# A change to a kernel

A Trainium2 kernel in raw Bass. Each change is traced through the code before it is run; then its result is given, and at the end why.

## The inputs

From the reference program:

~~~python
D_MODEL = 1024
BATCH = 1
SEQ = 256
DEPTH = 2
GRID_W = 64
CTX_LEN = 256
N_MIXERS = 3
N_MOD = 9
D_FF = 2816
MACARON_W = 0.5
NORM_EPS = 1e-6
NEG_INF = -1e9
DA_HEADS = 8
DA_HEAD_DIM = 64
DA_Q_BLOCK = 128
ROPE_BASE = 10000.0
ROPE_PAIRS = DA_HEAD_DIM // 4
NA_HEADS = 16
NA_HEAD_DIM = D_MODEL // NA_HEADS
NA_ROWS = 8
NA_COLS = 16
RW_HEAD = 64
RW_HEADS = D_MODEL // RW_HEAD
RW_DECAY_LORA = 64
RW_AAA_LORA = 64
RW_GATE_LORA = 160
RW_LN_EPS = 64e-5
HEAD_DIM = 64
N_EVEN = (DEPTH + 1) // 2
N_ODD = DEPTH // 2
D_FF_2 = ((8 * D_MODEL // 3 + 255) // 256) * 256
POOL_WINDOWS = (2, 4, 8, 16)
POOL_GROUPS = len(POOL_WINDOWS)
POOL_WIDTH = D_MODEL // 4
POOL_GC = POOL_WIDTH // POOL_GROUPS
ATTN_Q_HEADS = (3 * D_MODEL // 4) // HEAD_DIM
ATTN_KV_HEADS = ATTN_Q_HEADS // 3
GQA_GROUP = ATTN_Q_HEADS // ATTN_KV_HEADS
WINDOW = 128
ATTN_BLOCK = 128
ROPE_THETA = 10000.0
EVEN_IN = POOL_WIDTH + (ATTN_Q_HEADS + 2 * ATTN_KV_HEADS) * HEAD_DIM
CONV_CH = D_MODEL // 2
def setup_inputs(seed=0):
    out = dict(first_inputs(seed))
    for name, value in second_inputs(seed + 1).items():
        if name != "x":
            out[name + "_2"] = value
    return out
def setup_inputs(seed=0):
    import zlib
    import numpy as np
    out = dict(_drawn_inputs(seed))
    spreads = {}
    factors = {'na_rpb': 4.749,
     'ev_sink_2': 8.0,
     'cv_dw_b_2': 7.066,
     'cv_ln_g_2': 4.908,
     'cv_ln_b_2': 28.35,
     'ssm_conv_b_2': 3.985,
     'ssm_D_2': 6.189,
     'ssm_norm_w_2': 5.143}
    for name, (base, spread) in spreads.items():
        noise = np.random.default_rng([zlib.crc32(name.encode()), seed]).standard_normal(out[name].shape)
        drawn = base * np.exp(spread * noise) if base else spread * noise
        out[name] = jnp.asarray(drawn.astype(out[name].dtype))
    for name, factor in factors.items():
        out[name] = (out[name] * factor).astype(out[name].dtype)
    return out
~~~

## The kernel

This version passes the check below. Parts that the changes do not touch are left out, as marked.

~~~python
from contextlib import ExitStack
import numpy as np
import concourse.bass as bass
from concourse import mybir
F32 = mybir.dt.float32
F32R = mybir.dt.float32r
BF16 = mybir.dt.bfloat16
ACT = mybir.ActivationFunctionType
ALU = mybir.AluOpType
AX_X = mybir.AxisListType.X
P = 128
D = 1024
KT = D // P
SEQ = 256
BOTH = 2 * SEQ
DFF = 2816
FT = DFF // P
NF = FT // 2
EPS = 1e-6
HD = 64
CHUNK = 2 * P
COLS = KT * CHUNK
N_MOD = 9
GRID_W = 64
NA_H, NA_WIN = 16, 16
EV_QH = 12
CONV_K = 31
SSM_H, SSM_G = 16, 4
XBC = 2048
NEG = -1e9
FAR = -1e30
RING = 3
LEAD = 2
ADA_RING = 3
HOLD = 2, 3
EV_HEADS = [0, 3, 1, 4, 2, 5, 6, 9, 7, 10, 8, 11]
def param_columns():
    sizes = [("gain", 12 * KT), ("ada_b", 2 * N_MOD * KT),
             ("lam", 4 * HD), ("subln", 1), ("sink", EV_QH), ("pool_scale", 2), ("dw_w", 4 * CONV_K),
             ("dw_b", 4), ("ln_g", 4), ("ln_b", 4), ("cw", 16 * 4), ("cb", 16), ("a_log", 2 * SSM_H),
             ("dt_bias", 2 * SSM_H), ("skip", KT), ("ssm_norm", KT)]
    at, out = 0, {}
    for name, n in sizes:
        out[name] = (at, n)
# ... lines 45 to 51 stand in the diff
def ffn_of(s):
    return s // 3 * 2 + (s % 3 == 2)
def weight_plan():
    plan = []
    def ffn(s, c):
        plan.append((f"in{s}{'xc'[c]}", "w_ffn_in", ffn_of(s) * 2 * NF, 2 * NF, COLS))
        plan.append((f"out{s}{'xc'[c]}", "w_ffn_out", ffn_of(s) * NF, NF, COLS))
    ffn(0, 0)
    ffn(0, 1)
    plan.append(("v1x", "w_mix", 8, 4, COLS))
    plan.append(("qk1", "w_mix", 0, 8, COLS))
    plan.append(("v1c", "w_mix", 8, 4, COLS))
    plan.append(("out1x", "w_mix_out", 0, 4, COLS))
    plan.append(("out1c", "w_mix_out", 0, 4, COLS))
    for s in (2, 3):
        ffn(s, 0)
        ffn(s, 1)
    plan.append(("v4x", "w_mix", 20, 4, COLS))
    plan.append(("k4", "w_mix", 16, 4, COLS))
    plan.append(("v4c", "w_mix", 20, 4, COLS))
    plan.append(("q4", "w_mix", 12, 4, COLS))
    plan.append(("out4x", "w_mix_out", 4, 4, COLS))
    ffn(5, 0)
    ffn(6, 0)
    plan.append(("in7", "w_mix", 24, 6, COLS))
    plan.append(("out7x", "w_mix_out", 8, 4, COLS))
    ffn(8, 0)
    ffn(9, 0)
    plan.append(("in10", "w_mix", 30, 4, COLS))
    plan.append(("dt10", "w_dt", 0, 1, KT * 2 * SSM_H))
    plan.append(("in10b", "w_mix", 34, 12, COLS))
    plan.append(("out10x", "w_mix_out", 12, 6, COLS))
    ffn(11, 0)
    return plan
def ada_units(layer, m, conds):
    return [(layer, m, kt, conds) for kt in range(KT)]
def ada_plan(first):
    tiles, units = [], []
    for m in (2, 3, 4, 5, 6, 7):
        units += [[u] for u in ada_units(0, m, (0, 1))]
    spots = [first["in0x"] + 2 * f for f in range(6, NF)] + [first["out0x"] + j for j in range(NF)]
    spots += [first["in0c"] + 2 * f for f in range(NF)] + [first["out0c"] + j for j in range(NF - 1)]
    spots += [first["v1x"] + 3] + [first["qk1"] + j for j in (0, 1, 2, 2, 3, 4, 5, 5, 6, 7)]
    assert len(units) == len(spots), (len(units), len(spots))
    tiles += [(g, *u) for g, us in zip(spots, units) for u in us]
    units = [[u] for u in ada_units(0, 8, (0, 1))]
    for m in range(5):
        units += [[u] for u in ada_units(1, m, (0, 1))]
    for m in (5, 6, 7, 8):
        only_x = ada_units(1, m, (0,))
        units += [only_x[2 * n:2 * n + 2] for n in range(4)]
    spots = []
    for s in (2, 3):
        for c in "xc":
            spots += [first[f"in{s}{c}"] + 2 * f for f in range(1, NF)]
            spots += [first[f"out{s}{c}"] + j for j in range(NF) if j not in (1, 2, 4, 6)]
    assert len(units) <= len(spots), (len(units), len(spots))
    tiles += [(g, *u) for g, us in zip(spots, units) for u in us]
    return tiles
def build_program(nc, t, out):
    plan = weight_plan()
    slot_cols, first, count_of, source = [], {}, {}, []
    for name, src, row, n, cols in plan:
        first[name], count_of[name] = len(slot_cols), n
        slot_cols += [cols] * n
        order = [0, 2, 4, 1, 3, 5] + list(range(6, n)) if name == "in0x" else range(n)
        source += [(src, row + j) for j in order]
    n_slots = len(slot_cols)
    columns, n_columns = param_columns()
    ada = ada_plan(first)
    ada_done, ada_at = {}, {}
    for n, (g, layer, m, kt, conds) in enumerate(ada):
        ada_at.setdefault(g, []).append(n)
        ada_done[layer, m, conds] = n + 1
    first_after_da = next(n for n, a in enumerate(ada) if a[0] > first["in2x"])
    with ExitStack() as ctx:
        top = [(nc.sbuf_base + 31) // 32 * 32]
        def place(name, shape, dt, offset=None):
            item = 2 if dt == BF16 else 4
            size = (int(np.prod(shape[1:])) * item + 31) // 32 * 32
# ... lines 132 to 203 left out
        ada_used = sem("ada_used")
# ... lines 205 to 243 left out
        def load_table(func):
            n = chain["table"]
            chain["table"] += 1
            nc.scalar.activation(table_out[:, n:n + 1], eps_col, func)
# ... lines 248 to 259 left out
                await_rest(sp, g - RING)
            n = slot_cols[g]
            src, row = source[g]
            sp.dma_start(raw[:, g % RING, 0:n], t[src][row]).then_inc(raw_landed[g % RING], 16)
        def await_rest(eng, g):
            eng.wait_ge(w_lo_ready, g + 1)
        made = {"high": 0, "rest": 0}
        def highs(upto):
            while made["high"] <= min(upto, n_slots - 1):
                make_high(made["high"])
                made["high"] += 1
        def make_high(g):
            act = nc.scalar
            act.wait_ge(raw_landed[g % RING], 16 * (g // RING + 1))
            if g in lead_of:
                name = next(m for m, _, _, n, _ in plan if m.startswith("out") and first[m] + n == g - lead_of[g])
                act.wait_ge(w_used, first[name])
            elif ring_pos[g] >= RING:
                act.wait_ge(w_used, in_ring[ring_pos[g] - RING] + 1)
            n = slot_cols[g]
            act.activation(w_high(g)[:, 0:n], raw[:, g % RING, 0:n], ACT.Copy).then_inc(w_hi_ready, 1)
        def rests(upto):
            while made["rest"] <= min(upto, n_slots - 1):
                make_rest(made["rest"])
                made["rest"] += 1
        def make_rest(g):
            nc.vector.wait_ge(w_hi_ready, g + 1)
            n = slot_cols[g]
            nc.vector.tensor_tensor(w_rest(g)[:, 0:n], raw[:, g % RING, 0:n], w_high(g)[:, 0:n].bitcast(F32),
                                    ALU.subtract).then_inc(w_lo_ready, 1)
        def split_upto(s, c, j):
            name = f"out{s}{'xc'[c]}"
            n, g = count_of[name], first[name] + j + LEAD
            if s >= 4:
                g = min(g + (j >= n - 3), first[name] + n + 1)
            return g
        def await_high(eng, g):
            eng.wait_ge(w_hi_ready, g + 1)
        def two(ps, hi_a, hi_b, lo_a, first_):
            nc.tensor.matmul(ps, hi_a, hi_b, start=first_, stop=False)
            nc.tensor.matmul(ps, lo_a, hi_b, start=False, stop=False)
        def three(ps, hi_a, hi_b, lo_a, lo_b, first_, last_):
            nc.tensor.matmul(ps, hi_a, hi_b, start=first_, stop=False)
            nc.tensor.matmul(ps, hi_a, lo_b, start=False, stop=False)
            return nc.tensor.matmul(ps, lo_a, hi_b, start=False, stop=last_)
        pre_mods = [(0, 1, (1,)), (0, 0, (1,)), (0, 3, (0, 1)), (0, 4, (0, 1)), (0, 6, (0, 1)),
                    (0, 7, (0, 1)), (1, 0, (0, 1)), (1, 1, (0, 1)), (1, 3, (0, 1)), (1, 4, (0, 1)), (1, 6, (0,)),
                    (1, 7, (0,))]
        post_mods = [(0, 2, (0, 1)), (0, 5, (0, 1)), (0, 8, (0, 1)), (1, 2, (0, 1)), (1, 5, (0,)), (1, 8, (0,))]
        def sums_to(n):
            return 4 * len(FIRST_PAIRS) + sum(len(a[4]) for a in ada[:n + 1])
        def ada_slot(n):
            return (n + 2) % ADA_RING
        def load_first(sp, q):
            m, kt = FIRST_PAIRS[q]
            sp.dma_start(first_tiles[q][:], t["w_ada"][m * KT + kt:m * KT + kt + 2].rearrange("a p d -> p a d"))\
                .then_inc(first_landed[q], 16)
        def sum_first(tile, c, n):
            dve = nc.vector
            q, i = tile // 2, tile % 2
            m, kt = FIRST_PAIRS[q]
            dve.wait_ge(first_landed[q], 16)
            terms = first_terms if c == 0 and n % 2 else ada_terms
            if c and n:
                dve.wait_ge(ada_used, n)
            elif n >= 2:
                dve.wait_ge(ada_used, n - 1)
            dve.tensor_tensor_reduce(terms[:], first_tiles[q][:, i], cond[:, c], 1.0, 0.0, ALU.mult, ALU.add,
                                     mod_sum[:, m, c, kt + i:kt + i + 1]).then_inc(ada_used, 1)
        def take_first(half):
            dve = nc.vector
            kts = slice(4 * half, 4 * half + 4)
            dve.wait_ge(ada_used, 8 * half + 8)
            dve.tensor_tensor(B[:, 0, 0, kts], mod_sum[:, 0, 0, kts], pcol("ada_b", 4 * half, 4 * half + 4), ALU.add)
            link(dve, dve.tensor_tensor(mod_sum[:, 1, 0, kts], mod_sum[:, 1, 0, kts],
                                        pcol("ada_b", KT + 4 * half, KT + 4 * half + 4), ALU.add))
            dve.scalar_tensor_tensor(A[:, 0, 0, kts], mod_sum[:, 1, 0, kts], 1.0,
                                     pcol("gain", 4 * half, 4 * half + 4), ALU.add, ALU.mult)\
                .then_inc(first_mod_ready, 1)
        def sums_of_ctx(f):
# ... lines 340 to 345 stand in the diff
        def load_ada(sp, n):
            _, layer, m, kt, _ = ada[n]
            if n >= ADA_RING:
                sp.wait_ge(ada_used, sums_to(n - ADA_RING))
            elif n:
                sp.wait_ge(ada_used, 2 * len(FIRST_PAIRS) + n)
            sp.dma_start(ada_w[:, ada_slot(n)], t["w_ada"][(layer * N_MOD + m) * KT + kt])\
                .then_inc(ada_landed[n % ADA_RING], 16)
        def sum_ada(n):
            dve = nc.vector
            _, layer, m, kt, conds = ada[n]
            dve.wait_ge(ada_landed[n % ADA_RING], 16 * (n // ADA_RING + 1))
            if n == first_after_da:
                dve.wait_ge(cond_ready, 3)
            before = sums_to(n - 1)
            for i, c in enumerate(conds):
                if before + i:
                    dve.wait_ge(ada_used, before + i)
                dve.tensor_tensor_reduce(ada_terms[:], ada_w[:, ada_slot(n)], cond[:, c], 1.0, 0.0, ALU.mult,
                                         ALU.add, mod_sum[:, layer * N_MOD + m, c, kt:kt + 1]).then_inc(ada_used, 1)
            if kt == KT - 1:
                take_mod(layer, m, conds, n)
        def take_mod(layer, m, conds, n):
            dve = nc.vector
            lm, s = layer * N_MOD + m, 3 * layer + m // 3
            dve.wait_ge(ada_used, sums_to(n))
            bias = pcol("ada_b", lm * KT, (lm + 1) * KT)
            gain = pcol("gain", (2 * s + (m % 3 == 2)) * KT, (2 * s + 1 + (m % 3 == 2)) * KT)
            for c in conds:
                dst = B[:, s, c] if m % 3 == 0 else mod_sum[:, lm, c]
                ins = dve.tensor_tensor(dst, mod_sum[:, lm, c], bias, ALU.add)
            if m % 3:
                link(dve, ins)
                for c in conds:
                    if m % 3 == 1:
                        ins = dve.scalar_tensor_tensor(A[:, s, c], mod_sum[:, lm, c], 1.0, gain, ALU.add, ALU.mult)
                    else:
                        ins = dve.scalar_tensor_tensor(G[:, s, c], mod_sum[:, lm, c], 0.5 if s % 3 != 1 else 1.0,
                                                       gain, ALU.mult, ALU.mult)
            ins.then_inc(post_mod_ready if m % 3 == 2 else pre_mod_ready, 1)
        def await_pre_mod(eng, s, c):
            layer, m = s // 3, 3 * (s % 3)
            eng.wait_ge(pre_mod_ready, 1 + max(n for n, (l, k, cs) in enumerate(pre_mods)
                                               if l == layer and k in (m, m + 1) and c in cs))
        stored = []
        def store_post_mod(sp, s):
            layer, m = s // 3, 3 * (s % 3) + 2
            n = [(l, k) for l, k, _ in post_mods].index((layer, m))
            sp.wait_ge(post_mod_ready, n + 1)
            for c in post_mods[n][2]:
                stored.append((s, c))
                sp.dma_start(t["post_mod"][2 * s + c].rearrange("(k p) -> p k", p=P), G[:, s, c],
                             allow_slow_non_contiguous=True)\
                    .then_inc(post_mod_stored, 16)
        def load_post_gain(sp, s, c):
            p = PASSES.index((s, c))
            if p:
                sp.wait_ge(y_taken, 4 * p)
            if s < 6:
                sp.wait_ge(post_mod_stored, 16 * len(stored))
                row = t["post_mod"][2 * s + c]
            else:
                row = t["gain2"][2 * (s - 6) + 1]
            sp.dma_start(post_gain[:], row.partition_broadcast(P)).then_inc(post_gain_landed, 16)
        def load_pre_gain(sp, s):
            if s > 6:
                sp.wait_ge(xn_ready, 4 * PRES.index((s, 0)))
            sp.dma_start(pre_gain[:], t["gain2"][2 * (s - 6)].partition_broadcast(P)).then_inc(pre_gain_landed, 16)
        def y_pair(s, c, tt):
            if exposed(s) and s in FFNS and not behind_ffn(s):
                return banks[:, 1:4:2] if tt else pairs[2]
            return pairs[{(0, 0): [3, 1], (0, 1): [3, 1], (1, 0): [0, 1], (4, 0): [0, 1], (6, 0): [2, 1], (7, 0): [0, 1],
                          (9, 0): [2, 1]}.get((s, c), [3, 2])[tt]]
        def u_pair(s, c, tt):
            if s >= 5:
                return pairs[[3, 2][tt]]
            return pairs[[3, 2][tt]] if (s, c) in ((0, 0), (1, 1), (4, 1)) else pairs[0]
        def await_y(eng, s, c, tt):
            if tt == 0:
                eng.wait_ge(y_first_done, PASSES.index((s, c)) + 1)
# ... lines 426 to 787 left out
        def silu_both(s, c, f):
            act = nc.scalar
            act.wait_ge(in_summed, sums_before(s, c, f) + 1)
            act.activation(fa[:, f % 2], fa[:, f % 2], ACT.Silu).then_inc(silu_done, 2)
# ... lines 792 to 812 left out
        def silu_act(s, c, f, tt):
# ... lines 814 to 821 left out
            act.activation(fa[:, f % 2, tt], bank[gate_in(s, c, f, tt)][:, 0:SEQ], ACT.Silu).then_inc(silu_done, 1)
# ... lines 823 to 831 left out
        def ghi_act(s, c, f):
            act = nc.scalar
            n = gates_before(s, c) // 2 + f
            to = ghi[:, 2 * f:2 * f + 2]
            if by_token(s, c, f):
                act.wait_ge(gate_turned, turns_before(s, c, f) + 1)
                act.activation(to.rearrange("p a n -> p (a n)"), gate_bank(s, c, f), ACT.Copy).then_inc(ghi_done, 1)
            else:
                act.wait_ge(gate_done, 2 * n + 2)
                act.activation(to, gt[:, f % 2], ACT.Copy).then_inc(ghi_done, 1)
        def glo_dve(s, c, f):
            dve = nc.vector
            n = gates_before(s, c) // 2 + f
            dve.wait_ge(ghi_done, n + 1)
            whole = gate_bank(s, c, f) if by_token(s, c, f) else gt[:, f % 2].rearrange("p a n -> p (a n)")
            dve.tensor_tensor(glo[:, 2 * f:2 * f + 2].rearrange("p a n -> p (a n)"), whole,
                              ghi[:, 2 * f:2 * f + 2].rearrange("p a n -> p (a n)").bitcast(F32), ALU.subtract)\
                .then_inc(glo_done, 1)
        def out_pe(s, c, acts_hi, acts_lo, ready=None, after=None, between=None):
            pe = nc.tensor
            name = f"out{s}{'xc'[c]}"
            g0, n = first[name], count_of[name]
            def slot(j, tt):
                g = g0 + j
                await_high(pe, g)
                for kk in range(2):
                    k = 2 * j + kk
                    if ready:
                        ready(k, tt)
                    for half in range(2):
                        w = slice(kk * D + half * 512, kk * D + (half + 1) * 512)
                        two(y_pair(s, c, tt)[:, half], acts_hi(k, tt), w_high(g)[:, w], acts_lo(k, tt), k == 0)
                await_rest(pe, g)
                for kk in range(2):
                    k = 2 * j + kk
                    for half in range(2):
                        w = slice(kk * D + half * 512, kk * D + (half + 1) * 512)
                        ins = pe.matmul(y_pair(s, c, tt)[:, half], acts_hi(k, tt), w_rest(g)[:, w], start=False,
                                        stop=k == 2 * n - 1)
                if tt == 1:
                    ins.then_inc(w_used, 1)
                elif j == n - 1:
                    ins.then_inc(y_first_done, 1)
            hold = HOLD[s >= 4]
            for j in range(n - hold):
                slot(j, 0)
                slot(j, 1)
                if after:
                    after(j)
            for tt in range(2):
                for j in range(n - hold, n):
                    slot(j, tt)
                if between and tt == 0:
                    between()
            if after:
                after(n - 1)
        def ffn_out_pe(s, c):
            pe = nc.tensor
            b0 = gates_before(s, c)
            def ready(k, tt):
                if k == 0 and tt == 0:
                    p = PASSES.index((s, c))
                    if p and not exposed(s):
                        pe.wait_ge(y_taken, 4 * p)
                    pe.wait_ge(gate_done, b0 + 2 * NF - 2)
                if k == 0 and tt == 1 and by_token(s, c, NF - 1):
                    pe.wait_ge(gate_done, b0 + 2 * NF)
                if k % 2 == 0 and tt == 0:
                    pe.wait_ge(glo_done, b0 // 2 + k // 2 + 1)
            def after(j):
                if j == 0 and by_token(s, c, NF - 1):
                    turn_gate(s, c, NF - 1)
                if not exposed(s):
                    o = starts_beside(s, c)
                    if j == 2:
                        pe.wait_ge(gate_done, b0 + 2 * NF)
                        turn_pe(*o, 0)
                    if j == 6:
                        await_u(pe, *o, 0)
                        turn_pe(*o, 1)
# ... lines 912 to 919 stand in the diff
            highs(6)
            silu_act(0, 0, 1, 0)
            silu_act(0, 0, 1, 1)
            ghi_act(0, 0, 0)
            highs(7)
            silu_act(0, 0, 2, 0)
            silu_act(0, 0, 2, 1)
            ghi_act(0, 0, 1)
# ... lines 928 to 945 stand in the diff
            g0, g1 = first[f"in{s}{'xc'[c]}"], first[f"out{s}{'xc'[c]}"]
            if (s, c) == (0, 0):
                first_gates_act()
            for f in range(3 if (s, c) == (0, 0) else 0, NF):
                highs(g0 + 2 * f + LEAD)
                if f == 0:
                    if not exposed(s):
                        post_squares(*ends_beside(s, c), 1)
                        highs(g0 + 1 + LEAD)
                        post_take_root(*ends_beside(s, c), 1)
                        load_table(ACT.Silu)
                    if (s, c) == (2, 0):
                        silu_cond(0, 2)
                        silu_cond(1, 2)
                if f and not (exposed(s) and f == 1):
                    ghi_act(s, c, f - 1)
                highs(g0 + 2 * f + 1 + LEAD)
                gates_act(s, c, f)
                if exposed(s) and f == 1:
                    ghi_act(s, c, 0)
            for j in range(NF):
                if j == NF - 1 and s < 4:
                    post_squares(s, c, 0)
                highs(split_upto(s, c, j))
                if j == NF - 1 and s < 4:
                    post_take_root(s, c, 0)
                if j == 0:
                    ghi_act(s, c, NF - 1)
                    load_table(ACT.Sqrt)
                if not exposed(s):
                    o = starts_beside(s, c)
                    if j == 1:
                        stat_act(*o, 0)
                    if j == 2:
                        part_act(*o, 0)
                    if j == 4:
                        stat_act(*o, 1)
                    if j == 6:
                        part_act(*o, 1)
        def sums_at(g):
            for n in ada_at.get(g, []):
                sum_ada(n)
        def ffn_dve(s, c):
            g0, g1 = first[f"in{s}{'xc'[c]}"], first[f"out{s}{'xc'[c]}"]
            if (s, c) == (0, 0):
                first_gates_dve()
            for f in range(3 if (s, c) == (0, 0) else 0, NF):
                if f == 0 and not exposed(s):
                    post_scales(*ends_beside(s, c), 1)
                rests(g0 + 2 * f + LEAD)
                if f == 0 and not exposed(s):
                    post_add(*ends_beside(s, c), 1)
                sums_at(g0 + 2 * f)
                if (s, c) == (0, 0) and f < len(FIRST_CTX):
                    sums_of_ctx(f)
                if f and not (exposed(s) and f == 1):
                    glo_dve(s, c, f - 1)
                rests(g0 + 2 * f + 1 + LEAD)
                gates_dve(s, c, f)
                if exposed(s) and f == 1:
                    glo_dve(s, c, 0)
            for j in range(NF):
                if j == NF - 1 and s < 4:
                    post_scales(s, c, 0)
                    post_add(s, c, 0)
                rests(split_upto(s, c, j))
                if j == 0:
                    glo_dve(s, c, NF - 1)
                if not exposed(s):
                    o = starts_beside(s, c)
                    if j == 1:
                        stat_dve(*o, 0)
                    if j == 2:
                        part_dve(*o, 0)
                    if j == 4:
                        stat_dve(*o, 1)
                    if j == 6:
                        part_dve(*o, 1)
                sums_at(g1 + j)
        def hand_over_pe(s):
            turn_pe(s, 0, 0)
        def hand_over_act(s):
# ... lines 1028 to 1031 left out
            highs(begins[s] + 2)
# ... lines 1033 to 1038 left out
            if s in FFNS:
                load_table(ACT.Silu)
        def hand_over_dve(s):
# ... lines 1042 to 1046 left out
            rests(begins[s] + 2)
# ... lines 1048 to 1156 left out
        def out_act(s, c):
            n = count_of[f"out{s}{'xc'[c]}"]
            for j in range(n):
# ... lines 1160 to 1166 left out
                highs(split_upto(s, c, j))
# ... lines 1168 to 1174 left out
        def out_dve(s, c):
            n = count_of[f"out{s}{'xc'[c]}"]
            for j in range(n):
# ... lines 1178 to 1185 left out
                rests(split_upto(s, c, j))
# ... lines 1187 to 1191 left out
        def ctx_act(s, c):
# ... lines 1193 to 1198 left out
            if c == 2:
                part_act(s, 1, 1)
                load_table(ACT.Exp)
# ... lines 1202 to 1386 left out
        class DiffAttention:
# ... lines 1388 to 1443 left out
            def act(self, act):
                g0 = self.proj.g0
                for c in range(16):
                    if c == 0:
                        ctx_act(1, c)
                    highs(g0 + c + LEAD)
# ... lines 1450 to 1474 left out
            def dve(self, dve):
                g0 = self.proj.g0
                for c in range(16):
# ... lines 1478 to 1483 left out
                    rests(g0 + c + LEAD)
# ... lines 1485 to 1585 left out
            def attend_act(self):
                act, S = nc.scalar, self.sem
                n = len(self.items)
                for i in range(2, n + 3):
# ... lines 1590 to 1600 left out
                    if i == n:
                        load_table(ACT.Sqrt)
# ... lines 1603 to 1682 left out
        class Neighbourhood:
# ... lines 1684 to 1734 left out
            def act(self, act):
                g0 = self.proj.g0
                for c in range(16):
                    if c == 0:
                        ctx_act(4, c)
                    highs(g0 + c + LEAD)
# ... lines 1741 to 1761 left out
            def dve(self, dve):
                for c in range(16):
                    if c == 0:
                        ctx_dve(4, c)
                    rests(self.proj.g0 + c + LEAD)
# ... lines 1767 to 1775 left out
        class Even:
            def __init__(self, s=7):
# ... lines 1778 to 1793 left out
                self.mixed, self.taken, self.done = sem("pool_mixed"), sem("pool_taken"), sem("pool_done")
# ... lines 1795 to 1812 left out
            def last_turns_dve(self, i):
# ... lines 1814 to 1817 left out
                if i == 3:
                    rests(self.proj.g0 + 5 + LEAD)
# ... lines 1820 to 1825 left out
            def pe(self, pe):
# ... lines 1827 to 1858 left out
                pe.wait_ge(self.done, 4)
# ... lines 1860 to 1864 left out
            def act(self, act):
                g0 = self.proj.g0
                load_table(ACT.Exp)
                for c in range(6):
                    highs(g0 + c + LEAD)
# ... lines 1870 to 1892 left out
            def dve(self, dve):
                g0 = self.proj.g0
                for c in range(6):
                    if c < 4:
                        rests(g0 + c + LEAD)
                    if c == 2:
                        dve.wait_ge(const_landed, 16 * self.const)
                    if c == 5:
                        self.att.least(0)
                        rests(g0 + 4 + LEAD)
# ... lines 1903 to 1907 left out
                    if c == 4:
                        for n in range(2):
                            dve.wait_ge(self.taken, 3 + n)
                            dve.scalar_tensor_tensor(self.olo[:, n], bank[4 + n][:, 0:SEQ], pcol("pool_scale", n, n + 1),
                                                     self.ohi[:, n].bitcast(F32), ALU.mult, ALU.subtract)\
                                .then_inc(self.done, 2)
# ... lines 1914 to 1933 left out
        class Odd:
# ... lines 1935 to 2084 left out
            def act(self, act):
                S, g0 = self.sem, self.proj.g0
                ln_slot = slots4(ta)
                def silu_x(idx):
                    act.wait_ge(S["conv"], 6 * (idx // 2) + 5 + idx % 2)
                    act.activation(self.x[:, idx], self.x[:, idx], ACT.Silu).then_inc(S["x_done"], 1)
                for c in range(17):
                    highs(g0 + c + LEAD)
# ... lines 2093 to 2125 left out
                    else:
                        for m in range(2):
# ... lines 2128 to 2132 left out
                            else:
                                ins = act.activation(self.z[:, e - 26], bank[e % 4][:, 0:SEQ], ACT.Silu)
# ... lines 2135 to 2160 left out
                for hh in range(SSM_H):
# ... lines 2162 to 2181 left out
                    if hh == 14:
                        for n in range(4):
                            act.wait_ge(S["ln_scaled"], n + 1)
                            act.activation(self.g[:, n], self.g[:, n], ACT.Silu, scale=pcol("ln_g", n, n + 1),
# ... lines 2186 to 2189 left out
                load_table(ACT.Sqrt)
# ... lines 2191 to 2197 left out
            def dve(self, dve):
                S, g0 = self.sem, self.proj.g0
                for c in range(17):
                    rests(g0 + c + LEAD)
# ... lines 2202 to 2439 left out
        def silu_cond(c, n):
            nc.scalar.wait_ge(cond_landed[c], 16 * n)
            nc.scalar.activation(cond[:, c], cond[:, c], ACT.Silu).then_inc(cond_ready, 1)
# ... lines 2443 to 2448 left out
                spot = first["in2x"] + 2
            else:
                spot = first["in0x"] + 8 if n < ADA_RING else ada[n - ADA_RING][0] + AHEAD
            ada_after.setdefault(spot, []).append(n)
        store_after = {ada[ada_done[l, m, cs] - 1][0] + AHEAD + 1: 3 * l + m // 3 for l, m, cs in post_mods}
        store_spot = {s: g for g, s in store_after.items()}
        gain_spots = {(0, 0): 0, (0, 1): first["in0c"] + 1, (1, 0): first["v1x"] + 1, (1, 1): first["out1c"] + 1,
                      (2, 0): first["in2x"] + 1, (2, 1): first["in2c"] + 1, (3, 0): first["in3x"] + 1,
                      (3, 1): first["in3c"] + 1, (4, 0): first["v4x"] + 1, (7, 0): first["in7"] + 1,
                      (10, 0): first["in10"] + 1}
        for s in (5, 6, 8, 9, 11):
            gain_spots[s, 0] = first[f"in{s}x"] + 3
        gain_after = {}
        for (s, c), g in gain_spots.items():
            gain_after.setdefault(max(g + AHEAD, store_spot.get(s, -2) + 2), []).append((s, c))
        pre_gain_after = {gain_spots[s - 1, 0] + AHEAD: s for s in range(6, 12)}
        mixer_after = {first["in0c"] + 4: 1, first["v4x"] + AHEAD: 4, first["in7"] + AHEAD - 1: 7, first["in10"] + AHEAD: 10}
        def between_slots(sp, g):
            for s, c in gain_after.get(g, []):
                load_post_gain(sp, s, c)
            if g == first["in2x"] + 2:
                sp.wait_ge(mixers[1].sem["o_turned"], KT)
                load_cond(sp, 0)
                load_cond(sp, 1)
            for n in ada_after.get(g, []):
                load_ada(sp, n)
            if g in store_after:
                store_post_mod(sp, store_after[g])
            if g in pre_gain_after:
                load_pre_gain(sp, pre_gain_after[g])
            if g in mixer_after:
                s = mixer_after[g]
                if s > 1:
                    sp.wait_ge(w_used, first["v4x" if s == 4 else f"in{s}"] + 2 * (s > 4))
                mixers[s].loads(sp)
        block = ctx.enter_context(nc.Block())
        @block.sync
        def _(sp):
            load_cond(sp, 0)
            load_first(sp, 0)
            load_first(sp, 1)
            sp.dma_start(h[:, 0:2], t["tokens"][0:2].rearrange("a p d -> p a d")).then_inc(in_landed[0], 16)
            sp.dma_start(par[:], t["params"]).then_inc(par_landed, 16)
            sp.dma_start(ident[:], t["identity"]).then_inc(par_landed, 16)
            load_first(sp, 2)
            load_first(sp, 3)
            load_slot(sp, 0)
            load_first(sp, 4)
            load_slot(sp, 1)
            load_first(sp, 5)
            load_first(sp, 6)
            load_slot(sp, 2)
            load_first(sp, 7)
            load_cond(sp, 1)
            for g in range(RING, n_slots):
                load_slot(sp, g)
                if g == RING + 2:
                    sp.dma_start(h[:, 2:4], t["tokens"][2:4].rearrange("a p d -> p a d")).then_inc(in_landed[1], 16)
                between_slots(sp, g)
            for tt in range(2):
                sp.wait_ge(h_ready, 2 * post_event(11, 0, tt) + 2)
                sp.dma_start(out[tt], h[:, tt]).then_inc(out_done, 16)
            sp.wait_ge(out_done, 32)
        @block.gpsimd
        def _(pool):
            mixers[4].pool(pool)
            mixers[7].pool(pool)
            mixers[10].pool(pool)
        @block.scalar
        def _(act):
            act.wait_ge(const_ready, 2)
            load_table(ACT.Silu)
            silu_cond(0, 1)
            load_table(ACT.Sqrt)
            stat_square(0, 0, 0)
            act.wait_ge(pre_summed, 2)
            stat_square(0, 0, 1)
            stat_root(0, 0, 0)
            stat_root(0, 0, 1)
            first_normed_act(0)
# ... lines 2529 to 2537 stand in the diff
            load_table(ACT.Sqrt)
            out_act(1, 0)
            out_act(1, 1)
            for s in (2, 3):
                ffn_act(s, 0)
                ffn_act(s, 1)
            mixers[4].act(act)
            load_table(ACT.Sqrt)
            out_act(4, 0)
            for s in range(5, 12):
                hand_over_act(s)
                if s in mixers:
                    mixers[s].act(act)
                    load_table(ACT.Sqrt)
                    out_act(s, 0)
                else:
                    ffn_act(s, 0)
            post_square(11, 0, 0, 0)
            post_square(11, 0, 0, 1, wait_taken=True)
            post_take_root(11, 0, 0)
            post_square(11, 0, 1, 0)
            post_square(11, 0, 1, 1, wait_taken=True)
            post_take_root(11, 0, 1)
        @block.vector
        def _(dve):
            dve.memset(small[:, 0:1], EPS).then_inc(const_ready, 1)
            dve.memset(ones[:], 1.0).then_inc(const_ready, 1)
            dve.wait_ge(const_ready, 2)
            dve.wait_ge(cond_ready, 1)
            for n in range(4):
                sum_first(n, 0, n)
            first_stat_dve(0)
            first_stat_dve(1)
            for n in range(4, 8):
                sum_first(n, 0, n)
            dve.wait_ge(par_landed, 32)
            take_first(0)
            first_shift_dve(0)
            rests(0)
            first_part_dve(0)
            for n in range(8, 16):
                sum_first(n, 0, n)
                if n == 10:
                    rests(1)
                if n == 13:
                    rests(2)
            take_first(1)
            first_shift_dve(1)
            rests(3)
            first_part_dve(1)
            dve.wait_ge(cond_ready, 2)
            ffn_dve(0, 0)
            ffn_dve(0, 1)
            mixers[1].dve(dve)
            out_dve(1, 0)
            out_dve(1, 1)
            for s in (2, 3):
                ffn_dve(s, 0)
                ffn_dve(s, 1)
            mixers[4].dve(dve)
            out_dve(4, 0)
            for s in range(5, 12):
                hand_over_dve(s)
                if s in mixers:
                    mixers[s].dve(dve)
                    out_dve(s, 0)
                else:
                    ffn_dve(s, 0)
            for tt in range(2):
                post_scale(11, 0, tt, 1, 0)
                post_scale(11, 0, tt, 0, 1)
                post_average(11, 0, tt)
                post_add(11, 0, tt)
        @block.tensor
        def _(pe):
            pe.wait_ge(par_landed, 32)
            pe.wait_ge(const_ready, 2)
            turn_pe(0, 0, 0)
            turn_pe(0, 0, 1)
            for c in range(2):
# ... lines 2618 to 2767 left out
~~~

## The check

Each version is built for the chip and then run in the instruction-level simulator with its race detector on. The run must end, and the outputs must be finite and agree with the reference within bounds. A version can fail by a data race, a semaphore race, a deadlock, NaN or inf, wrong values, a read of memory that it has not written, or a refusal by the build. The simulator fills memory that was never written with NaN and refuses most reads of bytes that still belong to an earlier tile. The race detector takes semaphore waits and drains, with what follows from them, as order. Queue order serves between TensorE's matmuls and transposes, except in the row-tile case below; on another engine it does not order a compute instruction's write after an earlier compute instruction's read, whatever the distance. It also counts as data races, when nothing orders them, two engines on one PSUM bank and 32-partition quadrant, reads included; two matmuls from different row tiles of one tiling mode into one bank and quadrant; and two Pool instructions in which different Q7 cores both read or both write the same 16 partitions, the cores being counted from each operand's start partition. A wait on an engine's compute instruction covers its earlier compute instructions. Most reads of SBUF or PSUM bytes last written under another tensor's name are refused, padding included.

## Change 1, to the kernel above

~~~diff
--- before.py
+++ after.py
@@ -45,7 +45,7 @@
         at += n
     return out, at
 FIRST_PAIRS = [(1, 0), (1, 2), (0, 0), (0, 2), (1, 4), (1, 6), (0, 4), (0, 6)]
-FIRST_CTX = [[14, 15, 0], [5, 1, 6], [7, 2, 8], [3, 9, 4], [10, 11, 12], [13]]
+FIRST_CTX = [[14, 15, 0], [5, 1], [6, 7], [2, 8], [3], [4, 9], [10], [11], [12], [13], []]
 PASSES = [(0, 0), (0, 1), (1, 0), (1, 1), (2, 0), (2, 1), (3, 0), (3, 1)] + [(s, 0) for s in range(4, 12)]
 PRES = [(s, c) for s in range(5) for c in range(2)] + [(s, 0) for s in range(5, 12)]
 FFNS = [0, 2, 3, 5, 6, 8, 9, 11]
@@ -340,6 +340,7 @@
             done = 2 * len(FIRST_PAIRS) + sum(len(tiles) for tiles in FIRST_CTX[:f])
             for i, tile in enumerate(FIRST_CTX[f]):
                 sum_first(tile, 1, done + i)
+            nc.vector.wait_ge(ada_used, done + len(FIRST_CTX[f]))
             if f == len(FIRST_CTX) - 1:
                 take_mod(0, 1, (1,), -1)
                 take_mod(0, 0, (1,), -1)
@@ -912,8 +913,6 @@
             out_pe(s, c, lambda k, tt: ghi[:, k, tt * P:(tt + 1) * P], lambda k, tt: glo[:, k, tt * P:(tt + 1) * P],
                    ready, after)
         def first_gates_act():
-            highs(4)
-            load_table(ACT.Silu)
             highs(5)
             silu_act(0, 0, 0, 0)
             silu_act(0, 0, 0, 1)
@@ -928,18 +927,18 @@
         def first_gates_dve():
             rests(4)
             sums_of_ctx(0)
-            rests(5)
             gate_dve(0, 0, 0, 0)
             gate_dve(0, 0, 0, 1)
+            rests(5)
             sums_of_ctx(1)
-            rests(6)
             gate_dve(0, 0, 1, 0)
             gate_dve(0, 0, 1, 1)
+            rests(6)
             sums_of_ctx(2)
             glo_dve(0, 0, 0)
-            rests(7)
             gate_dve(0, 0, 2, 0)
             gate_dve(0, 0, 2, 1)
+            rests(7)
             glo_dve(0, 0, 1)
         def ffn_act(s, c):
             act = nc.scalar
@@ -2529,9 +2528,11 @@
             first_normed_act(1)
             highs(0)
             first_part_act(0)
+            highs(2)
+            load_table(ACT.Silu)
+            silu_cond(1, 1)
             highs(3)
             first_part_act(1)
-            silu_cond(1, 1)
             ffn_act(0, 0)
             ffn_act(0, 1)
             mixers[1].act(act)
~~~

### Trace

1. Hunks in order.
   - `FIRST_CTX` goes from 6 groups to 11.
   - `sums_of_ctx` gains `nc.vector.wait_ge(ada_used, done + len(FIRST_CTX[f]))`.
   - `first_gates_act` loses `highs(4)` and `load_table(ACT.Silu)`.
   - `first_gates_dve` moves `rests(5)`, `rests(6)` and `rests(7)` behind the gates (raw ring, `w_lo_ready`).
   - The scalar block gains `highs(2)`, the Silu load and an earlier `silu_cond(1, 1)` (`cond_ready`, `cond`).

2. Table contents. The new groups have 3+2+2+2+1+2+1+1+1+1+0 = 16 tiles: 14,15,0,5,1,6,7,2,8,3,4,9,10,11,12,13. Each of 0..15 occurs once. Groups 0, 1 and 2 are called in `first_gates_dve`. The loop `for f in range(3 ..., NF)` with NF = 22//2 = 11 calls 3..10. No tile is dropped, and `take_mod` runs at f = 10 instead of f = 5.

3. Does the added wait hang by itself? At f = 0, done = 16 and the wait is for 19, after three `sum_first` calls that each add 1 to 16. At f = 5, done = 16+10 = 26 and the wait is for 28, which is reached. At f = 10, done = 32 and the list is empty, so it asks for 32. Each value is met by earlier DVE instructions, as long as the queue gets there.

4. Scalar hunk. `highs` is cumulative: `made["high"]` makes 4 and 5 at `highs(5)`, so slot 4 is not lost. `highs(2)` needs raw slots 0..2, which SP loads without a ring wait. `silu_cond(1, 1)` waits for `cond_landed[1]` at 16; `load_cond(sp, 1)` is issued before the loop over g ≥ 3, so nothing depends on later ACT work. `highs(3)` needs slot 3, whose load awaits `w_lo_ready` ≥ 1 from `rests(0)`, and DVE issues that before its wait for `cond_ready` 2. The number of table loads is unchanged, so the columns of `table_out` do not grow. The activations inside `first_part_act` are left out.

5. DVE reordering: can a gate wait for a rest now behind it? Gate 0 needs the silu after `highs(5)`. Raw slot 5 is loaded after `await_rest(sp, 2)`, and `rests(4)` has run. Gate 1 needs the silu after `highs(6)`; raw 6 needs rest 3. Gate 2 needs the silu after `highs(7)`; raw 7 needs rest 4. Input slots 0..5 serve f = 0..2, and rest 5 comes before gates 1 and 2. The printed lines show no cycle here; the PE input side is left out.

6. Early ada loads. `load_ada` for n = 1 and 2 waits for `2 * len(FIRST_PAIRS) + n` = 17 and 18. These are still the sums of tiles 14 and 15, the first two of the context order in both versions. These waits keep their meaning.

7. Now the interleaving of `sum_ada` with the longer table. `ada_plan` puts its first units at `first["in0x"] + 2 * f for f in range(6, NF)`, so n = 0 sits at in0x+12, which is loop index f = 6. In `ffn_dve`, `sums_at(g0 + 2 * f)` precedes `if (s, c) == (0, 0) and f < len(FIRST_CTX): sums_of_ctx(f)`.

   `sum_ada(0)` computes `before = sums_to(n - 1)`. With n = 0 this is `4 * len(FIRST_PAIRS)` + 0 = 32, and `if before + i: dve.wait_ge(ada_used, before + i)` asks for 32 before its first reduce.

   What has been counted by then? The sixteen c = 0 sums give 16. Context groups 0..5 give 3+2+2+2+1+2 = 12. The total is 28. The four missing increments are tiles 10, 11, 12 and 13, in groups 6..9, all issued by DVE behind this wait.

8. Could anything else raise `ada_used`? The printed increments are in `sum_first` and `sum_ada`, both on `nc.vector`. The other ada sums come from `sums_at`, later on the same queue. Neither SP nor ACT increments it in printed lines. The semaphore is made in a visible line; some neighbouring lines are left out, but `sums_to` accounts exactly for these sums and no others. The old table had 3·5+1 = 16 tiles in groups 0..5, so 32 was reached at f = 5, just before this wait.

9. The consequence: DVE stands at 28 against 32. No `gate_dve` for f = 6 follows, `w_lo_ready` stops, and a later `await_rest` on SP cannot be met. SP also meets `load_ada(3)`, which needs `sums_to(0)` = 34. ACT and PE then run out of gates and raw slots.

10. Weighing. The reorderings in steps 4 and 5 show no fault in the printed lines. The self-wait in step 7 holds on every schedule, since a queue cannot pass its own blocked wait. No race was found before it. The forecast is a deadlock in the first FFN pass, at f = 6 on the Vector engine.

Verdict before the run: it deadlocks (chance of passing: 2 in 100).

### Result

The version deadlocked.

~~~text
DeadlockException: Deadlock detected!
simulate(): machine quiescent with 22 timeline(s) still parked — deadlock:
  core 0 I-11869: parked on SemWait { wait: SyncWait { sync_type: semaphore, id: 138, ant_name: Some("gate_done"), wait_mode: sem_ge_imm, wait_value: Some(14), wait_reg: None }, receive_overhead_ns: 12 }
  core 0 I-1383: parked on SemWait { wait: SyncWait { sync_type: semaphore, id: 160, ant_name: Some("const_landed"), wait_mode: sem_ge_imm, wait_value: Some(48), wait_reg: None }, receive_overhead_ns: 35 }
  core 0 I-1823: parked on SemWait { wait: SyncWait { sync_type: semaphore, id: 139, ant_name: Some("gate_turned"), wait_mode: sem_ge_imm, wait_value: Some(7), wait_reg: None }, receive_overhead_ns: 8 }
[cut]
~~~

## Trying a fix

Step 7 found this fault: `gate_done` at 14 is exactly what the missing f = 6 gates would reach, and `gate_turned` at 7 likely follows them. `const_landed` at 48 is likely a later mixer's wait; the rest is cut. Counts must follow the interleaved order.

~~~diff
--- before.py
+++ after.py
@@ -308,5 +308,6 @@
         post_mods = [(0, 2, (0, 1)), (0, 5, (0, 1)), (0, 8, (0, 1)), (1, 2, (0, 1)), (1, 5, (0,)), (1, 8, (0,))]
         def sums_to(n):
-            return 4 * len(FIRST_PAIRS) + sum(len(a[4]) for a in ada[:n + 1])
+            groups = FIRST_CTX[:(ada[n][0] - first["in0x"]) // 2] if n >= 0 else FIRST_CTX
+            return 2 * len(FIRST_PAIRS) + sum(len(tiles) for tiles in groups) + sum(len(a[4]) for a in ada[:n + 1])
         def ada_slot(n):
             return (n + 2) % ADA_RING
@@ -339,4 +340,5 @@
         def sums_of_ctx(f):
             done = 2 * len(FIRST_PAIRS) + sum(len(tiles) for tiles in FIRST_CTX[:f])
+            done += sum(len(a[4]) for a in ada if a[0] <= first["in0x"] + 2 * f)
             for i, tile in enumerate(FIRST_CTX[f]):
                 sum_first(tile, 1, done + i)
@@ -359,5 +361,5 @@
             if n == first_after_da:
                 dve.wait_ge(cond_ready, 3)
-            before = sums_to(n - 1)
+            before = sums_to(n) - len(conds)
             for i, c in enumerate(conds):
                 if before + i:
~~~

At f = 6 `sum_ada(0)` now waits for 28, which is reached; the context group follows from 30, and `load_ada(3)` waits for 30. At f = 10 the explicit wait asks for 42 before both `take_mod` calls, and the next sum also starts at 42. The remaining risk is in left-out lines: tiles 10 to 13 are read later than before, so memory they share with another tensor could be overwritten too early. Chance of passing: 77 in 100.

The patched version passed the check.

The pass confirms that counts taken in issue order cure the fault on the simulator; no chip ran it. All of the change stays, and `FIRST_CTX` keeps its 11 groups. What goes is the single base of 32 for all ada sums: `sums_to` now depends on the ada spots. The waits for 17 and 18 in `load_ada` need no mending. Tiles 2, 3, 4, 6, 8 and 9 also move to a later group than before.

## Why change 1 failed

The deciding rule comes from the code's own count: a wait must not ask for increments that stand behind it on the same queue. The old table protected these lines, since all its context sums were issued before the first ada sum. A chip would hang too (not run): the debugging page of the Trainium skill gives unsatisfiable semaphore waits as a cause of hangs.

The trace in hindsight. The forecast before the first run was right. Step 7 decided it, and recounted, it holds.

Steps 4, 5 and 8 leaned on left-out lines: `first_part_act`, the PE input side and the neighbours of `ada_used`. The patched version keeps the moved `rests`, the earlier `silu_cond(1, 1)`, the added wait in `sums_of_ctx` and the longer table, so those doubts are settled for this check. Which SP wait stalls first, touched in step 9, is not shown by the message and depends on the unprinted `AHEAD`.

To carry over. When work that raises a cumulative semaphore is moved among other work that raises it, recount every wait on that semaphore, on any queue. A wait that needs increments issued behind it on its own queue hangs, and one that leaves out increments issued before the work it stands for may pass too early.
